# A change to a kernel

A Trainium2 kernel in Tile. Each change is traced through the code before it is run; then its result is given, and at the end why.

## The inputs

From the reference program:

~~~python
D_MODEL = 1024
BATCH = 1
SEQ = 512
DEPTH = 2
HEAD_DIM = 64
D_FF = 2816
ROPE_THETA = 10000.0
NORM_EPS = 1e-6
NEG_INF = -1e30
A_HEADS = 4
A_VDIM = 2 * HEAD_DIM
A_OUT = A_HEADS * A_VDIM
A_QBLOCK = 128
A_SIZES = (2 * A_HEADS * HEAD_DIM, 2 * A_HEADS * HEAD_DIM, A_OUT)
A_COLS = sum(A_SIZES)
B_HEADS = 8
B_DIM = B_HEADS * HEAD_DIM
B_W_RANK = 64
B_A_RANK = 64
B_G_RANK = 128
B_GN_EPS = 64e-5
B_SIZES = (B_DIM, B_DIM, B_DIM, B_W_RANK, B_A_RANK, B_G_RANK)
B_COLS = sum(B_SIZES)
AB_COLS = A_COLS + B_COLS
C_HEADS = 8
C_KV_GROUPS = 2
C_HPG = C_HEADS // C_KV_GROUPS
C_OUT = C_HEADS * HEAD_DIM
C_KVW = C_KV_GROUPS * HEAD_DIM
CMP_BLOCK = 32
CMP_STRIDE = 16
CMP_HIDDEN = 256
SLC_BLOCK = 64
N_SELECT = 16
WINDOW = 512
C_QBLOCK = 64
FORCE_BONUS = 1e4
C_SIZES = (C_OUT, C_KVW, C_KVW, C_KVW, C_KVW, C_KVW, C_KVW, 3 * C_HEADS)
C_COLS = sum(C_SIZES)
D_HEADS = 4
D_QK = 64
D_V = 128
D_OUT = D_HEADS * D_V
D_CHUNK = 64
D_CONV = 4
D_COLS = sum(D_SIZES)
~~~

The reference program's inputs, by name, type and shape:

~~~text
x: float32 [1, 512, 1024]
ffa_norm: float32 [2, 1024]
ffa_gate: float32 [2, 1024, 2816]
ffa_up: float32 [2, 1024, 2816]
ffa_down: float32 [2, 2816, 1024]
mix_norm: float32 [2, 1024]
ffb_norm: float32 [2, 1024]
ffb_gate: float32 [2, 1024, 2816]
ffb_up: float32 [2, 1024, 2816]
ffb_down: float32 [2, 2816, 1024]
ab_w_in: float32 [1, 1024, 3328]
ab_w_out: float32 [1, 1024, 1024]
diff_lam: float32 [1, 4, 64]
diff_subln: float32 [1, 128]
rwkv_mu: float32 [1, 1792]
rwkv_w0: float32 [1, 512]
rwkv_w2: float32 [1, 64, 512]
rwkv_a0: float32 [1, 512]
rwkv_a2: float32 [1, 64, 512]
rwkv_g2: float32 [1, 128, 512]
rwkv_kk: float32 [1, 512]
rwkv_ka: float32 [1, 512]
rwkv_rk: float32 [1, 8, 64]
rwkv_lnw: float32 [1, 512]
rwkv_lnb: float32 [1, 512]
cd_w_in: float32 [1, 1024, 2848]
cd_w_out: float32 [1, 1024, 1024]
nsa_pe_k: float32 [1, 32, 64]
nsa_w1_k: float32 [1, 2048, 256]
nsa_w2_k: float32 [1, 256, 64]
nsa_pe_v: float32 [1, 32, 64]
nsa_w1_v: float32 [1, 2048, 256]
nsa_w2_v: float32 [1, 256, 64]
mlstm_conv_w: float32 [1, 4, 512]
mlstm_conv_b: float32 [1, 512]
mlstm_ig_b: float32 [1, 4]
mlstm_fg_b: float32 [1, 4]
mlstm_norm: float32 [1, 512]
final_norm: float32 [1024]
~~~

## The kernel

This version passes the check below. Parts that the changes do not touch are left out, as marked.

~~~python
import math
from contextlib import ExitStack, contextmanager, nullcontext
import numpy as np
import concourse.bass as bass
import concourse.tile as tile
from concourse import mybir
F32 = mybir.dt.float32
FR = mybir.dt.float32r
BF = mybir.dt.bfloat16
AF = mybir.ActivationFunctionType
ALU = mybir.AluOpType
AX = mybir.AxisListType
P = 128
T = 512
NT = T // P
D = 1024
KD = D // P
DFF = 2816
NF = DFF // P
HF = NF // 2
EPS = 1e-6
NEG = -1e30
LC = 64
NCH = T // LC
EH = math.exp(-0.5)
N_CMP = 31
LEVELS = (2, 4, 8, 16)
def _rope(pos):
    inv = (10000.0 ** (-np.arange(0, 64, 2, dtype=np.float32) / 64)).astype(np.float32)
    ang = np.asarray(pos, np.float32)[:, None] * inv[None, :]
    ang = np.concatenate([ang, ang], axis=-1).astype(np.float32)
    sgn = np.concatenate([-np.ones(32, np.float32), np.ones(32, np.float32)])
    cos, sin = np.cos(ang).T, np.sin(ang).T
    return np.tile(cos, (2, 1)), np.tile(sin, (2, 1)), np.tile(sin * sgn[:, None], (2, 1))
def _pack(parts):
    cols, at = [], {}
    n = 0
    for name, a in parts:
        a = np.asarray(a, np.float32).reshape(P, -1)
        at[name] = (n, a.shape[1])
        n += a.shape[1]
        cols.append(a)
    return np.ascontiguousarray(np.concatenate(cols, axis=1)), at
def _constants():
    p = np.arange(P)
    c128 = np.arange(P)
    s, t = (p % LC)[:, None], np.arange(LC)[None, :]
    main = [
        ("ident", np.eye(P)),
        ("ones", np.ones((P, P))),
        ("causal", np.where(c128[None, :] <= p[:, None], 0.0, NEG)),
        ("causal_t", np.where(p[:, None] <= c128[None, :], 0.0, NEG)),
    ]
    cos, sin, sins = _rope(np.arange(T))
    rope = [("cos", cos), ("sin", sins)]
    rwkv = [
        ("blk", (p[:, None] // LC == c128[None, :] // LC)),
        ("score", np.concatenate([s < t, s <= t], axis=1)),
        ("x1", (t % 2 == 1) & (s == t - 1)),
        ("eye2", s == t),
        ("lev", np.stack([(t // b % 2 == 1) & (s // b == t // b - 1) for b in LEVELS], axis=1)),
        ("reset", np.tile((np.arange(T) % LC != 0), (P, 1))),
    ]
    end = 16 * np.arange(N_CMP) + 31
    ccos, csin, _ = _rope(end)
    tok = np.arange(NT)[None, :, None] * P + p[:, None, None]
    valid = np.zeros((P, NT, 32), bool)
    valid[:, :, :N_CMP] = end[None, None, :] <= tok
    nsa = [
        ("ccos", np.concatenate([ccos, np.zeros((P, 1))], axis=1)),
        ("csin", np.concatenate([csin, np.zeros((P, 1))], axis=1)),
        ("cadd", np.where(valid, 0.0, NEG)),
        ("cmul", valid),
    ]
    return {"main": _pack(main), "rope": _pack(rope), "rwkv": _pack(rwkv), "nsa": _pack(nsa)}
CONST = _constants()
HALF = (slice(0, 64), slice(64, 128))
LAM0 = 0.8 - 0.6 * math.exp(-0.3 * 0)
H64 = lambda ap: ap.rearrange("p (c t) -> p c t", t=LC)
BUFS = {
    "": {"raw": 3, "wsp": 3, "tmp": 3},
    "ffn": {"xi": NT, "xn": 2, "g": 2, "u": 2, "hhi": HF, "hlo": HF},
    "m0": {"rkv": 4, "wag": 2, "tr": 4, "pc": 2, "AR": 2, "Sr0": 2, "Sr1": 2, "X": 3, "Y": 2, "w1": 2, "S": 7, "Sq": 2,
           "bonus": 1, "dq": 1, "dk": 1, "sm_m": 4, "sm_e": 2, "smT": 1, "z": 4, "ss": 2, "junk": 1},
    "m1": {"mqk": 4, "og": 4, "pair": 2, "mz": 3, "pe": 2, "pe_raw": 2, "nqs": 2, "nk": 2, "nkl": 2, "nv": 2, "ce": 2, "cst": 2, "nz": 3, "ethi": 2,
           "etlo": 2, "sm_m": 2, "sm_e": 5, "mvt": 1, "junk": 2},
}
BANKS = {"mm": 2, "s": 2, "t": 2, "ov": 1, "ms": 1}
TURNS = ("mm", "s", "t", "ov", "mm", "s", "t", "ms")
STREAMS0 = {"mm": "mm", "pi": "s", "s": "t", "pc": "ov", "py": "ms", "aux": "ms"}
STREAMS1 = {"aux": "ms", **{n: n for n in BANKS}}
AHEAD = {"inv": 200, "chain": 700}
AHEAD1 = {"k": 20, "comp": 100, "head": 50}
ORDER0 = [("in", 0), ("prep", 0), ("in", 1), ("inv", 0), ("din", 0), ("in", 2), ("chain", 0), ("inv", 1), ("attn", 0),
          ("chain", 1), ("in", 3), ("inv", 2), ("chain", 2), ("din", 1), ("out", 0), ("attn", 1), ("din", 2), ("attn", 2),
          ("din", 3), ("inv", 3), ("attn", 3), ("out", 1), ("out", 2), ("chain", 3), ("out", 3)]
ORDER1 = [("v", 0), ("kvc", 0), ("k", 0), ("q", 0), ("q", 1), ("comp", 0), ("gates", 0), ("v", 1), ("q", 2),
          ("q", 3), ("og", 0), ("k", 1), ("nsa", 3), ("qk", 0), ("qk", 1), ("qk", 2), ("nsa", 2), ("og", 1), ("og", 2),
          ("qk", 3), ("og", 3), ("act", 0), ("val", 0), ("head", 0), ("nsa", 1), ("val", 1), ("head", 1), ("nsa", 0), ("val", 2),
          ("head", 2), ("val", 3), ("head", 3), ("outc", 0), ("outm", 0)]
OUT_LAST = ORDER1[-1][0]
SCALE_DVE = ((1, 1), (3, 1))
class Trunk:
    def __init__(self, ctx, tc, a):
        self.tc, self.nc, self.a = tc, tc.nc, a
        nc = self.nc
        pool = lambda name, bufs, **kw: ctx.enter_context(tc.tile_pool(name=name, bufs=bufs, **kw))
        self.cp = pool("cp", 1)
        self.xp = pool("xp", KD)
        self.xwp = pool("xwp", KD)
        self.raw = pool("raw", BUFS[""]["raw"])
        self.wsp = pool("wsp", BUFS[""]["wsp"])
        self.tmp = pool("tmp", BUFS[""]["tmp"])
        self.ps = pool("ps", 1, space=bass.MemoryType.PSUM)
        self.x, self.vecs = [None] * KD, {}
        self.xw = [None] * KD
        self.rstd = None
        self.table, self.looked_up = None, []
        self.norm_next = True
        arr, at = CONST["main"]
        main = self.cp.tile([P, arr.shape[1]], F32, name="c_main")
        self.main = lambda name: main[:, at[name][0]:at[name][0] + P]
        self.ident, self.ones, self.causal_t = self.main("ident"), self.main("ones"), self.main("causal_t")
        self.load_main = lambda c0, c1: nc.sync.dma_start(main[:, c0:c1], a["c_main"][:, c0:c1])
        self.eps = self.cp.tile([P, 1], F32, name="eps")
        nc.vector.memset(self.eps, EPS)
        self.identb = self.cp.tile([P, P], BF, name="identb")
        self.causal = self.cp.tile([P, 2 * P], BF, name="causal")
    @contextmanager
    def phase(self, name, streams):
        with self.tc.tile_pool(name=name, bufs=1, reuse_waits="tile") as pool:
            self.pool, self.streams, self.turn, self.bufs = pool, streams, 0, BUFS[name]
            yield pool
    def psum(self, stream="mm"):
        if isinstance(self.streams, dict):
            tag = self.streams[stream]
        elif stream == "aux":
            tag = TURNS[-1]
        else:
            tag = self.streams[self.turn % len(self.streams)]
            self.turn += 1
        return self.ps.tile([P, T], F32, name="ps", tag="ps_" + tag, bufs=BANKS[tag])
    def temp(self):
        return self.tmp.tile([P, T], F32, name="t", tag="t")
    def tile(self, name, shape=(P, T), dt=F32):
        return self.pool.tile(list(shape), dt, name=name, bufs=self.bufs.get(name, 1))
    def behind(self, ins, before):
        for b in before:
            self.tc.add_manual_dep(ins.ins, b.ins.name, mybir.DependencyInfo(
                mybir.DependencyClass.NoSync, mybir.DependencyReason.DATA), reason="table")
        return ins
    def act(self, *args, **kw):
        ins = self.nc.scalar.activation(*args, **kw)
        if self.table is not None:
            self.behind(ins, [self.table])
        self.looked_up.append(ins)
    def use_table(self, name):
        load = self.nc.scalar.preload_act_table_set(name)
        self.table = self.behind(load, self.looked_up)
        self.looked_up = []
    def log_exp_table(self):
        self.use_table("natural_log_exp_and_others")
    def load_const(self, pool, name):
        arr, at = CONST[name]
        t = pool.tile([P, arr.shape[1]], F32, name=f"c_{name}")
        self.nc.sync.dma_start(t, self.a[f"c_{name}"])
        return {k: t[:, o:o + n] for k, (o, n) in at.items()}, at
    def load_vectors(self, rows, dma):
        nc = self.nc
        total = sum(n for _, _, n in rows)
        vr = self.tile("vr", (total, P))
# ... lines 172 to 177 left out
        vecs = self.cp.tile([P, total], F32, name="vecs_" + rows[0][0])
# ... lines 179 to 202 left out
    def vec(self, name, i):
        return self.vecs[name][:, i:i + 1]
    def mm3(self, out, w, x, start, stop):
        mm = self.nc.tensor.matmul
        mm(out, w[0], x[0], start=start, stop=False)
        mm(out, w[0], x[1], start=False, stop=False)
        mm(out, w[1], x[0], start=False, stop=stop)
    def weights(self, srcs, shape):
        nc = self.nc
        n = shape[0] * shape[1]
        view = lambda t: t[:, :n].rearrange("p (k c) -> p k c", k=shape[0])
        raw = self.raw.tile([P, D], F32, name="wraw")
# ... lines 215 to 219 left out
        hi = self.wsp.tile([P, D], FR, name="whi")
        lo = self.wsp.tile([P, D], FR, name="wlo")
# ... lines 222 to 224 left out
    def column_weights(self, w, *cols):
        if len(cols) == 1 and isinstance(cols[0], int):
            cols = ((0, cols[0], P),)
        return self.weights([(o, w[:, c:c + n].rearrange("(k p) c -> p k c", p=P)) for o, c, n in cols], (KD, P))
    def split_x(self, src, k, scale=None):
        nc = self.nc
        hi = self.xwp.tile([P, T], FR, name="xhi", tag="xhi")
        lo = self.xwp.tile([P, T], FR, name="xlo", tag="xlo")
        if scale is None:
            nc.scalar.activation(hi, src, AF.Copy)
            nc.vector.tensor_sub(lo, src, hi.bitcast(F32))
        else:
            nc.scalar.activation(hi, src, AF.Copy, scale=scale)
            nc.vector.scalar_tensor_tensor(lo, src, scale, hi.bitcast(F32), op0=ALU.mult, op1=ALU.subtract)
        return hi, lo
    def set_x(self, k, xt, norm=None):
        nc = self.nc
        self.x[k], self.norm_next = xt, norm is not None
        if norm is not None:
            self.xw[k] = self.split_x(xt, k, norm(k))
        self.add_square(k)
        if k == KD - 1 and norm is not None:
            self.set_rstd()
    def add_square(self, k):
        nc = self.nc
        sq = self.temp()
        nc.scalar.activation(sq, self.x[k], AF.Square)
        if k == 0:
            self.acc = sq
        else:
            (nc.gpsimd if self.norm_next else nc.vector).tensor_add(self.acc, self.acc, sq)
    def set_rstd(self):
        nc = self.nc
        p = self.psum("aux")
        with self.tc.high_priority(-20):
            nc.tensor.matmul(p, self.ones, self.acc, start=True, stop=True)
        s = self.temp()
        self.act(s, p, AF.Sqrt, bias=self.eps, scale=1.0 / D)
        self.rstd = self.cp.tile([P, T], F32, name="rstd")
        nc.vector.reciprocal(self.rstd, s)
    def load_x(self, norm, first=()):
        nc, a = self.nc, self.a
        self.load_main(0, P)
        xs = [self.tile("xi", (P, D)) for t in range(NT)]
# ... lines 269 to 276 left out
        def keep(k):
            self.x[k] = self.xp.tile([P, T], F32, name="x")
            nc.scalar.activation(self.x[k], ps[k], AF.Copy)
# ... lines 280 to 287 left out
    def after_load(self):
        nc = self.nc
        self.load_main(P, 4 * P)
        for k in range(KD):
            self.add_square(k)
        self.set_rstd()
        nc.vector.tensor_copy(self.identb, self.ident)
        nc.vector.memset(self.causal[:, :P], 0.0)
        nc.vector.tensor_copy(self.causal[:, P:], self.main("causal"))
        self.late_vectors()
    def ffn(self, wg, wu, wd, norm, load=None, out=None):
        nc = self.nc
        with self.phase("ffn", TURNS if load is None else TURNS[:-1]):
            if load is not None:
                self.load_x(load, (wg, wu))
            for half in range(2):
                hs = []
                for i in range(HF):
# ... lines 306 to 315 left out
                    g = self.tile("g")
                    nc.vector.tensor_mul(g, pg, self.rstd)
                    self.act(g, g, AF.Silu)
                    u = self.tile("u")
                    nc.vector.tensor_mul(u, pu, self.rstd)
                    nc.vector.tensor_mul(u, u, g)
                    hi, lo = self.tile("hhi", dt=FR), self.tile("hlo", dt=FR)
# ... lines 323 to 345 left out
    def project(self, *cols):
        w = self.column_weights(self.w_in, *cols)
        p = self.psum("mm")
        for k in range(KD):
            self.mm3(p, (w[0][:, k], w[1][:, k]), self.xw[k], k == 0, k == KD - 1)
        return p
    def scaled(self, name, *cols, scale=None):
        p = self.project(*cols)
        t = self.tile(name) if name else self.temp()
        if scale is None:
            self.nc.vector.tensor_mul(t, p, self.rstd)
        else:
            self.nc.vector.scalar_tensor_tensor(t, p, scale, self.rstd, op0=ALU.mult, op1=ALU.mult)
        return t
    def out_project(self, w, rows, outs, last, norm, ring=None):
        nc = self.nc
        os_, ws = [], []
        if ring:
            ohi, olo = [self.tile(ring, (P, 2, T), FR).rearrange("p a t -> p (a t)") for _ in range(2)]
        else:
            ohi = self.wsp.tile([P, D], FR, name="whi")
            olo = self.wsp.tile([P, D], FR, name="wlo")
# ... lines 368 to 401 left out
    def rope(self, t, out):
        nc = self.nc
        sw = self.temp()
        for b in range(4):
            nc.sync.dma_start(sw[b * 32:b * 32 + 32, :], t[(b ^ 1) * 32:(b ^ 1) * 32 + 32, :])
        nc.vector.tensor_mul(sw, sw, self.trig["sin"])
        nc.vector.tensor_mul(out, t, self.trig["cos"])
        nc.vector.tensor_add(out, out, sw)
        return out
    def to_tokens(self, t, out, stream, rows=P):
        nc = self.nc
        p = self.psum(stream)
        for i in range(NT):
            nc.tensor.transpose(p[:, i * rows:(i + 1) * rows], t[:rows, i * P:(i + 1) * P], self.ident[:rows, :rows])
        nc.scalar.activation(out, p[:, :NT * rows].rearrange("p (a b) -> p a b", b=rows), AF.Copy)
        return out
    def to_columns(self, toks, stream):
        p = self.psum(stream)
        for i, t in enumerate(toks):
            self.nc.tensor.transpose(p[:, i * P:(i + 1) * P], t, self.ident)
        return p
    def softmax_rows(self, score, G, i, z):
# ... lines 424 to 426 left out
        if i < 2:
            nc.tensor.matmul(s[:, :G * n], self.identb, self.causal[:, None, 2 * P - n:].to_broadcast([P, G, n]),
                             start=True, stop=False)
            for j in range(G):
                score(s[:, j * n:(j + 1) * n], j, False, j == G - 1)
        else:
            score(s[:, :n], 0, True, False)
            nc.tensor.matmul(s[:, i * P:n], self.identb, self.causal[:, P:], start=False, stop=True)
        m = self.tile("sm_m", (P, 4))
        nc.vector.tensor_reduce(m[:, :G], s[:, :G * n].rearrange("p (h t) -> p h t", t=n), AX.X, ALU.max, negate=True)
        e = self.tile("sm_e")
        for j in range(G):
            self.act(e[:, j * n:(j + 1) * n], s[:, j * n:(j + 1) * n], AF.Exp, bias=m[:, j:j + 1], accum_out=z[:, j:j + 1])
        return e
    def transpose_rows(self, e, n, stream):
        nc = self.nc
        p = self.psum(stream)
        for j in range(n):
            nc.tensor.transpose(p[:, j * P:(j + 1) * P], e[:, j * P:(j + 1) * P], self.ident)
        t = self.tile("smT", (P, NT, P))
        nc.vector.tensor_copy(t[:, :n, :].rearrange("p a b -> p (a b)"), p[:, :n * P])
        return t
    def mix0(self, norm):
        a = self.a
        self.w_in, w_out = a["ab_w_in"][0], a["ab_w_out"][0]
        with self.phase("m0", STREAMS0):
# ... lines 453 to 456 left out
            self.dkl = [self.tile("dkl", (P, 2, T), FR)]
            for t in self.dkl:
                for c in range(2):
                    self.nc.gpsimd.memset(t[HALF[1 - c], c, :].bitcast(F32), 0.0)
            low = self.rwkv_low()
            for step, i in ORDER0:
# ... lines 463 to 483 left out
    def shifted(self, c0, row, name):
        nc = self.nc
        p = self.project(c0)
        pr = self.tile("pr", (P, T + 1))
        nc.vector.memset(pr[:, 0:1], 0.0)
        nc.vector.tensor_mul(pr[:, 1:], p, self.rstd)
        t = self.temp()
        nc.scalar.activation(t, pr[:, :T], AF.Copy, scale=self.vec("mu", row))
        out = self.tile(name)
        nc.vector.scalar_tensor_tensor(out, pr[:, 1:], self.mu1[:, row:row + 1], t, op0=ALU.mult, op1=ALU.add)
        return out
    def rwkv_low(self):
        nc = self.nc
        self.mu1 = self.tile("mu1", (P, 14))
        nc.vector.tensor_scalar(self.mu1, self.vecs["mu"], -1.0, 1.0, op0=ALU.mult, op1=ALU.add)
        self.gneps = self.tile("gneps", (P, 2))
        nc.vector.memset(self.gneps[:, 0:1], 64e-5)
        nc.vector.memset(self.gneps[:, 1:2], 1e-12)
        wa = self.shifted(6 * T, 12, "wa")
        gl = self.shifted(6 * T + P, 13, "gl")
        self.act(wa[:64, :], wa[:64, :], AF.Tanh)
        self.act(gl, gl, AF.Sigmoid)
        return wa, gl
    def rwkv_in(self, hp):
        return {"in": [self.shifted((3 + i) * T + hp * P, 4 * i + hp, "rkv") for i in range(3)]}
    def rwkv_prep(self, hp, R, low):
        nc = self.nc
        mm = nc.tensor.matmul
# ... lines 512 to 515 left out
        wag = R["wag"] = self.tile("wag", (P, 2, P))
# ... lines 517 to 519 left out
        p = self.psum("pi")
        mm(p, wag[:64, 0, :], wa[:64, :], start=True, stop=True)
        sig = self.tile("tr")
        self.act(sig, p, AF.Sigmoid, bias=self.vec("w0", hp))
        p = self.psum("pi")
        mm(p, wag[64:, 0, :], wa[64:, :], start=True, stop=True)
        av = self.tile("tr")
        self.act(av, p, AF.Sigmoid, bias=self.vec("a0", hp))
        yield
        self.log_exp_table()
        s = self.tile("tr")
        nc.vector.tensor_tensor_scan(s, K0["reset"], sig, 0.0, ALU.mult, ALU.add)
        end = H64(s)[:, :, LC - 1:LC]
        pc = R["pc"] = self.tile("pc", (P, NCH))
        self.act(pc, end.rearrange("p c o -> p (c o)"), AF.Exp, scale=-EH)
        d = self.tile("tr")
        nc.vector.tensor_sub(H64(d), H64(s), end.to_broadcast([P, NCH, LC]))
        AR = R["AR"] = self.tile("AR", (P, NCH, P))
        BK = R["BK"] = self.tile("BK", (P, NCH, P))
# ... lines 539 to 543 left out
        sq = s
        nc.scalar.activation(sq, k, AF.Square, scale=self.vec("kk", hp))
        p = self.psum("pi")
        mm(p, K0["blk"], sq, start=True, stop=True)
        yield
        self.act(sq, p, AF.Ln, bias=self.gneps[:, 1:2])
# ... lines 550 to 552 left out
        nc.vector.tensor_mul(sq, sq, av)
        for j, h in enumerate(HALF):
            nc.vector.tensor_mul(BK[h, :, 64 * j:64 * j + 64], H64(sq)[h], H64(d)[h])
        nc.vector.tensor_scalar(av, av, 1.0, self.vec("ka", hp), op0=ALU.subtract, op1=ALU.mult)
        nc.vector.scalar_tensor_tensor(k, av, 1.0, k, op0=ALU.add, op1=ALU.mult)
        for j, h in enumerate(HALF):
            nc.vector.tensor_mul(BK[h, :, 64 - 64 * j:128 - 64 * j], H64(k)[h], H64(d)[h])
        yield
        nc.vector.scalar_tensor_tensor(r, r, self.vec("rk", hp), k, op0=ALU.mult, op1=ALU.mult)
        p = self.psum("pi")
        mm(p, K0["blk"], r, start=True, stop=True)
        bonus = R["bonus"] = self.tile("bonus")
        nc.vector.tensor_mul(bonus, p, v)
    def rwkv_inverse(self, R):
        nc = self.nc
        mm = nc.tensor.matmul
        K0 = self.k0
        AR, BK = R["AR"], R["BK"]
# ... lines 571 to 574 left out
        for j in range(2):
            Sa.append(self.tile(f"Sa{j}", square))
            Sr.append(self.tile(f"Sr{j}", square))
        for q in range(2):
            ps = [self.psum("pi") for _ in HALF]
            for c in range(4):
                for p, h in zip(ps, HALF):
                    mm(p[:, c * P:(c + 1) * P], BK[h, 4 * q + c, :], AR[h, 4 * q + c, :], start=True, stop=True)
            for j, p in enumerate(ps):
                for i, t in enumerate((Sa[j], Sr[j])):
# ... lines 585 to 587 left out
        A, X, Y = [self.tile(n, square) for n in "AXY"]
        for j, h in enumerate(HALF):
            nc.vector.transpose(flat(A)[h], flat(Sa[j])[h])
            nc.vector.tensor_mul(X[h], Sa[j][h], bc(K0["x1"])[h])
        nc.vector.tensor_add(X, X, bc(K0["eye2"]))
        nc.vector.transpose(flat(Y), flat(X))
        def products(lhs, rhs):
            p = self.psum("pi")
            for c in range(NCH):
                for h in HALF:
                    mm(p[h, c * LC:(c + 1) * LC], lhs[h, c, :], rhs[h, c, :], start=True, stop=True)
            return H64(p)
        for li in range(len(LEVELS)):
            yield
            p = products(A, X)
            W = self.tile("W", square)
            nc.vector.tensor_mul(W, p, bc(K0["lev"][:, li * LC:(li + 1) * LC]))
            p = products(Y, W)
            X2, Y2 = self.tile("X", square), self.tile("Y", square)
            nc.vector.tensor_add(X2, X, p)
            nc.vector.transpose(flat(Y2), flat(X2))
            X, Y = X2, Y2
# ... lines 610 to 612 left out
        Q = self.tile("W", square)[:, :, :32]
        p = self.psum("pi")
        for c in range(NCH):
            for j in range(2):
                mm(p[hi[j], c * 32:(c + 1) * 32], Sa[j][lo[j], c, 32:], Y[lo[j], c, :32], start=True, stop=True)
        nc.vector.tensor_copy(Q[hi[0]], half(p, hi[0]))
        nc.scalar.activation(Q[hi[1]], half(p, hi[1]), AF.Copy)
        p = self.psum("pi")
        for c in range(NCH):
            for j in range(2):
                mm(p[lo[j], c * 32:(c + 1) * 32], Q[hi[j], c, :], X[hi[j], c, 32:], start=True, stop=True)
        nc.vector.tensor_copy(X[lo[0], :, 32:], half(p, lo[0]))
        nc.scalar.activation(X[lo[1], :, 32:], half(p, lo[1]), AF.Copy)
        R["X"] = X
    def rwkv_chain(self, hp, R, low):
        nc = self.nc
        mm = nc.tensor.matmul
# ... lines 630 to 633 left out
        BT = self.tile("BT", (P, NCH, P))
# ... lines 635 to 639 left out
        UV = self.tile("UV", (P, NCH, P))
        vs = self.tile("BV").rearrange("p (m o t) -> p m o t", o=2, t=LC)
# ... lines 642 to 653 left out
        for c in range(NCH):
            for j, h in enumerate(HALF):
                kr = HALF[1 - j]
                mm(p[h, c * LC:(c + 1) * LC], Sa[j][kr, c, :], UV[kr, c, 64 * j:64 * j + 64], start=True, stop=True)
        BV = self.tile("BV")
        nc.scalar.activation(BV, p, AF.Copy)
        S, Ss = None, []
        for c in range(NCH):
            w1 = BV[:, c * LC:(c + 1) * LC]
            if S is not None:
                pw = self.psum("pc")
                for j, h in enumerate(HALF):
                    mm(pw[h, :64], AR[h, c, :LC], S[h, :], start=True, stop=True)
                w2 = self.tile("w1", (P, LC))
                nc.vector.tensor_add(w2, pw[:, :64], w1)
                w1 = w2
            pu = self.psum("pc")
            for j, h in enumerate(HALF):
                mm(pu[h, :64], X[h, c, :], w1[h, :], start=True, stop=True)
            nc.vector.tensor_copy(UV[:64, c, :64], pu[:64, :64])
            nc.scalar.activation(UV[64:, c, 64:], pu[64:, :64], AF.Copy)
            if c < NCH - 1:
                ps = self.psum("pc")
                for j, h in enumerate(HALF):
                    mm(ps[h, :64], BT[:, c, 64 * j:64 * j + 64], UV[:, c, 64 * j:64 * j + 64], start=True, stop=True)
                S2 = self.tile("S", (P, LC))
                decay = pc[:, c + 1:c + 2]
                if S is None:
                    nc.vector.tensor_scalar(S2, ps[:, :64], decay, None, op0=ALU.mult)
                else:
                    sd = self.tile("Sq", (P, LC))
# ... lines 685 to 687 left out
                S = S2
        py = self.psum("py")
        for c in range(NCH):
            for j, h in enumerate(HALF):
                mm(py[h, c * LC:(c + 1) * LC], UV[:, c, 64 * j:64 * j + 64], Sr[j][:, c, :], start=c == 0, stop=False,
                   skip_group_check=True)
        for c in range(1, NCH):
            for h in HALF:
                mm(py[h, c * LC:(c + 1) * LC], Ss[c - 1][h, :], AR[h, c, LC:], start=False, stop=c == NCH - 1,
                   skip_group_check=True)
        y, q = self.tile("BV"), self.tile("W", (P, NCH, LC)).rearrange("p c x -> p (c x)")
        nc.scalar.activation(y, py, AF.Copy)
        p = self.psum("pc")
        mm(p, K0["blk"], y, start=True, stop=True)
        nc.vector.scalar_tensor_tensor(y, p, -1.0 / 64, y, op0=ALU.mult, op1=ALU.add)
        nc.scalar.activation(q, y, AF.Square)
        p = self.psum("pc")
        mm(p, K0["blk"], q, start=True, stop=True)
        self.act(q, p, AF.Ln, bias=self.gneps[:, 0:1], scale=1.0 / 64)
        self.act(q, q, AF.Exp, scale=-0.5)
        nc.vector.scalar_tensor_tensor(y, y, self.vec("lnw", hp), q, op0=ALU.mult, op1=ALU.mult)
        nc.vector.scalar_tensor_tensor(y, y, self.vec("lnb", hp), R["bonus"], op0=ALU.add, op1=ALU.add)
        p = self.psum("pc")
        mm(p, R["wag"][:, 1, :], gl, start=True, stop=True)
        out = self.tile("ob")
        nc.vector.tensor_mul(out, p, y)
        return out
    def diff_lambda(self):
# ... lines 716 to 719 left out
        ls = self.tile("ls", (P, 2))
# ... lines 721 to 723 left out
        self.nlam = self.tile("nlam", (P, 1))
        nc.vector.tensor_sub(self.nlam, ls[:, 1:2], ls[:, 0:1])
        nc.vector.tensor_scalar(self.nlam, self.nlam, -LAM0, None, op0=ALU.add)
        self.sub8 = self.tile("sub8", (P, 1))
        nc.vector.tensor_scalar(self.sub8, self.vec("subln", 0), 1.0 - LAM0, None, op0=ALU.mult)
    def diff_in(self, h):
# ... lines 730 to 732 left out
        q = self.tile("dq", (P, 2, T), FR)
        for c, rows in enumerate(HALF):
            nc.scalar.activation(q[rows, c, :], t[rows], AF.Copy)
            nc.vector.tensor_sub(q[HALF[1 - c], c, :], t[rows], q[rows, c, :].bitcast(F32))
        t = self.scaled(None, T + h * P)
        t = self.rope(t, t)
        k, kl = self.tile("dk", (P, 2, T), FR), self.dkl[0]
        for c, rows in enumerate(HALF):
            for r in HALF:
                nc.scalar.activation(k[r, c, :], t[rows], AF.Copy)
            nc.vector.tensor_sub(kl[rows, c, :], t[rows], k[rows, c, :].bitcast(F32))
        v = self.to_tokens(self.scaled(None, 2 * T + h * P), self.tile("vtok", (P, NT, P)), "s")
        return q, k, kl, v
    def diff_attend(self, q, k, kl, v):
        nc = self.nc
        mm = nc.tensor.matmul
        on = self.tile("on", (P, NT, P))
        for i in range(NT):
            n = (i + 1) * P
            z = self.tile("z", (P, 2))
            def score(c):
                def emit(out, j, start, stop):
                    mm(out, q[:, c, i * P:n], k[:, c, :n], start=start, stop=False)
                    mm(out, q[:, c, i * P:n], kl[:, c, :n], start=False, stop=stop)
                return emit
            e0, e1 = [self.softmax_rows(score(c), 1, i, z[:, c:c + 1]) for c in range(2)]
# ... lines 759 to 767 left out
            ss = self.tile("ss", (P, 1))
            nc.scalar.activation(on[:, i, :], po[:, :P], AF.Square, accum_out=ss)
            self.act(ss, ss, AF.Ln, bias=self.eps, scale=1.0 / P)
            self.act(ss, ss, AF.Exp, scale=-0.5)
            nc.vector.tensor_scalar(on[:, i, :], po[:, :P], ss, None, op0=ALU.mult)
        p = self.to_columns([on[:, i, :] for i in range(NT)], "s")
        out = self.tile("oa")
        nc.vector.tensor_scalar(out, p, self.sub8, None, op0=ALU.mult)
        return out
    def mix1(self, norm):
        a = self.a
        self.w_in, w_out = a["cd_w_in"][0], a["cd_w_out"][0]
        with self.phase("m1", STREAMS1):
            self.k1, _ = self.load_const(self.pool, "nsa")
            self.trig, _ = self.load_const(self.pool, "rope")
            N, M = {"q": self.tile("nq", (P, 4, T))}, {}
            N["out"], N["blk"] = self.tile("oc", (P, 4, T)), self.tile("blk", (P, 4, P))
            self.nc.gpsimd.memset(N["blk"], 0.0)
            for step, i in ORDER1:
                with self.tc.high_priority(AHEAD1[step]) if AHEAD1.get(step) else nullcontext():
                    self.mix1_step(step, i, N, M, w_out, norm)
    def mix1_step(self, step, i, N, M, w_out, norm):
# ... lines 790 to 803 left out
        elif step == "nsa":
            self.nsa_rows(N, i)
        elif step == "qk":
            M["qk", i] = self.mlstm_in(i)
        elif step == "og":
            M["og", i] = self.scaled("og", 2336 + i * P)
        elif step == "act":
            self.use_table("silu_and_others")
            for t in (M["qk", j] for j in range(4)):
                self.act(t, t, AF.Silu)
            self.use_table("sigmoid_and_others")
            for t in (M["og", j] for j in range(4)):
                self.act(t, t, AF.Sigmoid)
            self.log_exp_table()
        elif step == "val":
            M["vt", i] = self.mlstm_values(i)
        elif step == "head":
            M["om", i] = self.mlstm_head(i, M["gates"], [M["qk", j] for j in range(4)], M["vt", i], M["og", i])
        elif step == "outm":
            parts = [self.halves(self.tile("pair", (P, 2, T), FR)) for _ in range(2)], [[self.tile("mqk", dt=FR)] for _ in range(4)]
            self.out_project4(w_out, T, P, [M["om", k] for k in range(4)], parts, OUT_LAST == step, norm)
        else:
            parts = [[self.halves(self.tile(n, shape, FR)) for _ in range(2)]
                     for n, shape in (("nv", (P, NT, 2, 2, 64)), ("nk", (P, 2, T)))]
            self.out_project4(w_out, 0, 64, [N["out"][:, k] for k in range(4)], parts, OUT_LAST == step, norm)
    def halves(self, t):
        names = " ".join("abcd"[:len(t.shape) - 1])
        t = t.rearrange(f"p {names} -> p ({names})")
        return [t[:, :T], t[:, T:]]
    def mix1_gates(self):
        nc, a = self.nc, self.a
        g = self.scaled(None, (0, 1280, 24), (32, 2328, 4), (64, 2332, 4))
        bias = self.tile("gbias", (P, 1))
        nc.sync.dma_start(bias[32:36, :], a["mlstm_ig_b"].rearrange("o h -> h o"))
        nc.sync.dma_start(bias[64:68, :], a["mlstm_fg_b"].rearrange("o h -> h o"))
        self.act(g[:24, :], g[:24, :], AF.Sigmoid)
        gt = self.to_tokens(g, self.tile("gt", (P, NT, 24)), "s", rows=24)
        li, lf = self.temp()[:4, :], self.temp()[:4, :]
        y, b = self.tile("pm", (P, T + 3))[:4, :T], self.tile("dm")[:4, :]
        m = self.tile("fm", (4, T))
        nc.vector.tensor_scalar(li, g[32:36, :], bias[32:36, :], None, op0=ALU.add)
        nc.vector.tensor_scalar(y, g[64:68, :], bias[64:68, :], None, op0=ALU.add)
        nc.scalar.activation(lf, y, AF.Abs)
        self.log_exp_table()
        self.act(lf, lf, AF.Exp, scale=-1.0)
        self.act(lf, lf, AF.Ln, bias=1.0)
        nc.vector.scalar_tensor_tensor(lf, y, 0.0, lf, op0=ALU.min, op1=ALU.subtract)
        nc.vector.memset(y, 1.0)
        nc.vector.tensor_tensor_scan(b, y, lf, 0.0, ALU.mult, ALU.add)
        nc.vector.tensor_sub(li, li, b)
        nc.vector.tensor_tensor_scan(m, li, li, 0.0, ALU.max, ALU.max)
        nc.vector.tensor_add(b, b, m)
        ccol = self.to_tokens(li, self.tile("ccol", (P, NT, 4)), "s", rows=4)
        mcol = self.to_tokens(b, self.tile("mcol", (P, NT, 4)), "s", rows=4)
        self.act(mcol, mcol, AF.Exp, scale=-1.0)
        return gt, m, ccol, mcol
    def mlstm_in(self, i):
        nc = self.nc
        p = self.project(1304 + i * P)
        pr = self.tile("pm", (P, T + 3))
        nc.vector.memset(pr[:, :3], 0.0)
        nc.vector.tensor_mul(pr[:, 3:], p, self.rstd)
        t = self.tile("mqk")
        nc.scalar.activation(t, pr[:, :T], AF.Identity, scale=self.vec("cw", i), bias=self.vec("cb", i))
        for j in range(1, 4):
            nc.vector.scalar_tensor_tensor(t, pr[:, j:j + T], self.vec("cw", 4 * j + i), t, op0=ALU.mult, op1=ALU.add)
        return t
    def mlstm_values(self, h):
        v = self.scaled(None, 1816 + h * P)
        vt = self.tile("mvt", (P, NT, P + 1))
        self.nc.vector.memset(vt[:, :, P:], 1.0)
        self.to_tokens(v, vt[:, :, :P], "ms")
        return vt
    def mlstm_head(self, h, gates, qk, vt, og):
        nc = self.nc
        mm = nc.tensor.matmul
        _, m, ccol, mcol = gates
        rows = HALF[h % 2]
        q, k = qk[h // 2][rows], qk[2 + h // 2][rows]
        p = self.psum("ms")
        mm(p, self.ident[:4, h:h + 1].to_broadcast([4, P]), m, start=True, stop=True)
        pm = self.tile("pm", (P, T + 3))[:, :T]
        nc.scalar.activation(pm, p, AF.Copy)
        dm = self.tile("dm")
        nc.vector.tensor_sub(dm.rearrange("p (a b) -> p a b", b=P), pm.rearrange("p (a b) -> p a b", b=P),
                             self.causal_t[:, None, :].to_broadcast([P, NT, P]))
        ws = []
        for r in range(NT):
            s0 = r * P
            if r % 2 == 0:
                pair = self.tile("pair", (P, 2, T))
            w = pair[:, r % 2]
            c = ccol[:, r, h:h + 1]
            self.act(w[:, s0:s0 + P], dm[:, s0:s0 + P], AF.Exp, bias=c, scale=-1.0)
            if r < NT - 1:
                self.act(w[:, s0 + P:], pm[:, s0 + P:], AF.Exp, bias=c, scale=-1.0)
            p = self.psum("ms")
            mm(p[:, s0:], k[:, s0:s0 + P], q[:, s0:], start=True, stop=True)
            nc.vector.scalar_tensor_tensor(w[:, s0:], p[:, s0:], 0.125, w[:, s0:], op0=ALU.mult, op1=ALU.mult)
            ws.append(w)
        hn = self.tile("hn", (P, NT, P))
        z = self.tile("mz", (P, 2, NT))
        for s in range(NT):
            p = self.psum("ms")
            for r in range(s + 1):
                mm(p[:, :P + 1], ws[r][:, s * P:(s + 1) * P], vt[:, r, :], start=r == 0, stop=r == s)
            zs = z[:, 0, s:s + 1]
            nc.scalar.activation(zs, p[:, P:P + 1], AF.Abs)
            nc.vector.tensor_max(zs, zs, mcol[:, s, h:h + 1])
            nc.vector.reciprocal(zs, zs)
            nc.vector.tensor_scalar(hn[:, s, :], p[:, :P], zs, None, op0=ALU.mult)
            junk = self.tile("junk", (P, P))
            nc.scalar.activation(junk, hn[:, s, :], AF.Square, accum_out=z[:, 1, s:s + 1])
        self.act(z[:, 1, :], z[:, 1, :], AF.Ln, bias=self.eps, scale=1.0 / P)
        self.act(z[:, 1, :], z[:, 1, :], AF.Exp, scale=-0.5)
        nc.vector.tensor_mul(hn, hn, z[:, 1, :][:, :, None].to_broadcast([P, NT, P]))
        p = self.to_columns([hn[:, s, :] for s in range(NT)], "ms")
        nc.vector.scalar_tensor_tensor(og, p, self.vec("mn", h), og, op0=ALU.mult, op1=ALU.mult)
        return og
    def compress(self, zts, buf):
        nc, a = self.nc, self.a
        zs = buf.rearrange("p (w m g n) -> p w m g n", w=2, m=16, g=2)
        w1 = []
        for w_, (zt, side) in enumerate(zip(zts, "kv")):
            z2 = self.tile("pair", (P, 2, T))
            nc.scalar.activation(z2[:64, 0, :], zt[:64, :], AF.Copy)
            nc.sync.dma_start(z2[64:, 0, :T - 1], zt[:64, 1:])
            nc.sync.dma_start(z2[:64, 1, :], zt[64:, :])
            nc.scalar.activation(z2[64:, 1, :T - 1], zt[64:, 1:], AF.Copy)
            pe = self.tile("pe", (P, 16))
            pr = self.tile("pe_raw", (16, P))
            nc.sync.dma_start(pr, a[f"nsa_pe_{side}"][0].rearrange("(m o) d -> m (o d)", o=2))
            p = self.psum("ms")
            nc.tensor.transpose(p[:, :16], pr, self.ident[:16, :16])
            nc.vector.tensor_copy(pe, p[:, :16])
            for m in range(16):
                nc.vector.tensor_scalar(zs[:, w_, m, :, :N_CMP], z2[:, :, 2 * m:2 * m + 16 * (N_CMP - 1) + 1:16],
                                        pe[:, m:m + 1], None, op0=ALU.add)
            w1.append(a[f"nsa_w1_{side}"][0].rearrange("(m p) c -> p m c", p=P))
        ph = self.psum("ov")
        for m0 in range(0, 16, 4):
            ws = []
            for w_ in range(2):
                ws.append(self.tile("nkl", (P, 2, T)).rearrange("p g t -> p (g t)").rearrange("p (m c) -> p m c", m=4))
                nc.sync.dma_start(ws[w_], w1[w_][:, m0:m0 + 4, :])
            for m in range(4):
                for w_, rows in enumerate(HALF):
                    nc.tensor.matmul(ph[rows, :2 * P], zs[:, w_, m0 + m].rearrange("p g n -> p (g n)"), ws[w_][:, m, :],
                                     start=m0 + m == 0, stop=m0 + m == 15)
        both = self.tile("hn", (P, NT, P)).rearrange("p a b -> p (a b)")
        hx, hr = both[:, :2 * P], both[:, 2 * P:]
        nc.scalar.activation(hx, ph[:, :2 * P], AF.Copy)
        nc.scalar.activation(hr, ph[:, :2 * P], AF.Square)
        nc.vector.tensor_scalar(hr, hr, 0.044715, 1.0, op0=ALU.mult, op1=ALU.add)
        nc.vector.tensor_mul(hr, hr, hx)
        nc.vector.tensor_scalar(hr, hr, -40.0, None, op0=ALU.max)
        self.act(hr, hr, AF.Exp, scale=-2.0 * math.sqrt(2.0 / math.pi))
        nc.vector.tensor_scalar(hr, hr, 1.0, None, op0=ALU.add)
        nc.vector.reciprocal(hr, hr)
        nc.vector.tensor_mul(hr, hr, hx)
        p = self.psum("ms")
        for i in range(2):
            nc.tensor.transpose(p[:, i * P:(i + 1) * P], hr[:, i * P:(i + 1) * P], self.ident)
        hid = self.tile("hid", (P, 2, 2, 64))
        nc.vector.tensor_copy(hid.rearrange("p i w c -> p (i w c)"), p[:, :2 * P])
        return hid
    def nsa_compress(self, N):
        nc, a = self.nc, self.a
        mm = nc.tensor.matmul
        w2 = self.tile("w2", (P, 2, 3, 64))
        nc.sync.dma_start(w2[:, :, 0, :], a["nsa_w2_k"][0].rearrange("(i p) d -> p i d", p=P))
        nc.sync.dma_start(w2[:, :, 2, :], a["nsa_w2_v"][0].rearrange("(i p) d -> p i d", p=P))
        nc.vector.tensor_scalar(w2[:, :, 1, :32], w2[:, :, 0, 32:], -1.0, None, op0=ALU.mult)
        nc.vector.tensor_copy(w2[:, :, 1, 32:], w2[:, :, 0, :32])
        hid = N["c"][:, :, 0]
        p = self.psum("ms")
        for w_ in range(2):
            for g in range(2):
                for i in range(2):
                    mm(p[64 * g:64 * g + 64, w_ * 32:w_ * 32 + N_CMP], w2[:, i, w_, :], hid[:, i, g * 32:g * 32 + N_CMP],
                       start=i == 0, stop=i == 1)
        kcmp = self.tile("kcmp", (P, 2, N_CMP))
        nc.vector.tensor_mul(kcmp[:, 0, :], p[:, :N_CMP], self.k1["ccos"][:, :N_CMP])
        nc.vector.tensor_mul(kcmp[:, 1, :], p[:, 32:32 + N_CMP], self.k1["csin"][:, :N_CMP])
        nc.vector.tensor_add(kcmp[:, 0, :], kcmp[:, 0, :], kcmp[:, 1, :])
        hid = N["c"][:, :, 1]
        p = self.psum("ms")
        for h in range(4):
            for g in range(2):
                for i in range(2):
                    mm(p[32 * h:32 * h + N_CMP, g * 64:g * 64 + 64], hid[:, i, g * 32:g * 32 + N_CMP], w2[:, i, 2, :],
                       start=i == 0, stop=i == 1, tile_position=(0, 32 * h))
        vcmp = self.tile("vcmp", (P, 2, 2, 64), FR)
        nc.vector.memset(vcmp.bitcast(F32), 0.0)
        for h in range(4):
            r = slice(32 * h, 32 * h + N_CMP)
            self.stack_parts(vcmp[r], p[r, :P].rearrange("p (g e) -> p g e", g=2))
        N["kcmp"], N["vcmp"] = kcmp, vcmp
    def stack_parts(self, out, p):
        self.nc.scalar.activation(out[..., 0, :], p, AF.Copy)
        self.nc.vector.tensor_sub(out[..., 1, :], p, out[..., 0, :].bitcast(F32))
    def split_rows(self, p, name, shape):
        hi, lo = [self.tile(name + n, shape, FR) for n in ("hi", "lo")]
        self.nc.scalar.activation(hi, p, AF.Copy)
        self.nc.vector.tensor_sub(lo, p, hi.bitcast(F32))
        return hi, lo
    def nsa_values(self, t):
        p = self.psum("t")
        for i in range(NT):
            self.nc.tensor.transpose(p[:, i * P:(i + 1) * P], t[:, i * P:(i + 1) * P], self.ident)
        v = self.tile("nv", (P, NT, 2, 2, 64), FR)
        self.stack_parts(v, p.rearrange("p (a g d) -> p a g d", a=NT, g=2))
        return v
    def nsa_keys(self, t):
        nc = self.nc
        t = self.rope(t, t)
        hi = self.temp().bitcast(FR)
        nc.scalar.activation(hi, t, AF.Copy)
        k, lo = self.tile("nk", (P, 2, T), FR), self.tile("nkl", (P, 2, T), FR)
        for g, rows in enumerate(HALF):
            nc.gpsimd.memset(lo[HALF[1 - g], g, :].bitcast(F32), 0.0)
            nc.vector.tensor_sub(lo[rows, g, :], t[rows], hi[rows].bitcast(F32))
        for g in range(2):
            for rows in HALF:
                nc.gpsimd.dma_start(k[rows, g, :], hi[HALF[g]])
        return k, lo
    def nsa_queries(self, N, i, g):
        nc = self.nc
        q = N["q"][HALF[g], :, i * P:(i + 1) * P]
        out = self.tile("nqs", (P, 4, P), FR)
        nc.scalar.activation(out[HALF[g]], q, AF.Copy)
        nc.vector.tensor_sub(out[HALF[1 - g]], q, out[HALF[g]].bitcast(F32))
        return out
    def nsa_rows(self, N, i):
        nc = self.nc
        mm = nc.tensor.matmul
        flat = lambda v: v.rearrange("p s d -> p (s d)")
        cmp = self.nsa_compressed(N, i)
        for g in range(2):
            po = self.psum("ov")
            for part in cmp[g]:
                mm(po, flat(N["vcmp"][:, g]), part, start=part is cmp[g][0], stop=False)
            q = self.nsa_queries(N, i, g)
            for b in range(2):
                self.nsa_selected(N, b, i, g, q, po)
            out = N["out"][HALF[g], :, i * P:(i + 1) * P]
            po = po.rearrange("p (h q) -> p h q", q=P)
            nc.scalar.activation(out, po[64:], AF.Copy)
            nc.vector.tensor_add(out, out, po[:64])
    def nsa_selected(self, N, b, i, g, q, po):
        nc = self.nc
        mm = nc.tensor.matmul
# ... lines 1056 to 1058 left out
        G = max(1, NT // (i + 1))
        es = []
        for h in range(0, 4, G):
            hh = 4 * g + h
            z = self.tile("nz", (P, 4))[:, :G]
            def score(out, j, start, stop):
                mm(out, q[:, h + j, :], k[:, g, :n], start=start, stop=False)
                mm(out, q[:, h + j, :], kl[:, g, :n], start=False, stop=stop)
            e = self.softmax_rows(score, G, i, z)
            nc.vector.reciprocal(z, z)
# ... lines 1069 to 1076 left out
        for j in range(i + 1):
# ... lines 1078 to 1081 left out
            for part in parts:
                mm(po, vv[:, j, g].rearrange("p s d -> p (s d)"), part, start=False, stop=b == 1 and j == i and part is parts[1])
    def nsa_compressed(self, N, i):
        nc = self.nc
        mm = nc.tensor.matmul
# ... lines 1087 to 1089 left out
        e = self.tile("ce", (P, 8, N_CMP))
        bc = lambda t, n=8: t[:, i * 32:i * 32 + N_CMP][:, None, :].to_broadcast([P, n, N_CMP])
        for g in range(2):
            p = self.psum("s")
            p3 = p[:, :P].rearrange("p (h n) -> p h n", n=32)
            for h in range(4):
                mm(p3[:, h, :N_CMP], q[HALF[g], h, cols], kcmp[HALF[g], 0, :], start=True, stop=True)
            nc.vector.tensor_add(e[:, 4 * g:4 * g + 4], p3[:, :, :N_CMP], bc(self.k1["cadd"], 4))
        st = self.tile("cst", (P, 2, 8))
# ... lines 1099 to 1116 left out
    def finish_part(self, k):
        nc = self.nc
        if k == 0:
            self.xo = self.tile("xo", (P, NT, D))
        xn = self.tile("xn")
        nc.scalar.activation(xn, self.x[k], AF.Copy, scale=self.vec("fin", k))
        p = self.psum()
        for t in range(NT):
            nc.tensor.transpose(p[:, t * P:(t + 1) * P], xn[:, t * P:(t + 1) * P], self.ident)
        nc.vector.tensor_copy(self.xo[:, :, k * P:(k + 1) * P], p.rearrange("p (t f) -> p t f", t=NT))
    def finish(self, out):
        nc = self.nc
        p = self.psum("aux")
        for t in range(NT):
            nc.tensor.matmul(p[:, t:t + 1], self.acc[:, t * P:(t + 1) * P], self.ones[:, :1], start=True, stop=True)
        r = self.tile("fr", (P, NT))
        self.act(r, p[:, :NT], AF.Sqrt, bias=self.eps, scale=1.0 / D)
# ... lines 1134 to 1141 left out
def tile_trunk(tc, a, out):
    with ExitStack() as ctx:
        tr = Trunk(ctx, tc, a)
        norm = lambda name, layer: (lambda k: tr.vec(name, KD * layer + k))
        for layer in range(2):
            tr.ffn(a["ffa_gate"][layer], a["ffa_up"][layer], a["ffa_down"][layer], norm("mix", layer),
                   norm("ffa", 0) if layer == 0 else None)
            (tr.mix0, tr.mix1)[layer](norm("ffb", layer))
            tr.ffn(a["ffb_gate"][layer], a["ffb_up"][layer], a["ffb_down"][layer], norm("ffa", 1) if layer == 0 else None,
                   out=out if layer == 1 else None)
_INS = ['x', 'ffa_norm', 'ffa_gate', 'ffa_up', 'ffa_down', 'mix_norm', 'ffb_norm', 'ffb_gate', 'ffb_up', 'ffb_down',
# ... lines 1153 to 1156 left out
_OUTS = [((1, 512, 1024), 'float32')]
def kernel(**inputs):
# ... lines 1159 to 1161 left out
    from concourse.bass_utils import run_bass_kernel_spmd as _run
    nc = _bacc.Bacc("TRN2", target_bir_lowering=False, num_devices=1)
    arrays, aps = {}, {}
    given = {name: np.ascontiguousarray(inputs[name]) for name in _INS}
    given.update({f"c_{name}": arr for name, (arr, _) in CONST.items()})
    for name, a in given.items():
        arrays[f"in_{name}_dram"] = a
        aps[name] = nc.dram_tensor(f"in_{name}_dram", a.shape, _mybir.dt.from_np(a.dtype), kind="ExternalInput").ap()
    (shape, dtype), = _OUTS
    out = nc.dram_tensor("out_0_dram", shape, _mybir.dt.from_np(np.dtype(dtype)), kind="ExternalOutput").ap()
# ... lines 1172 to 1176 left out
~~~

## The check

Each version is built for the chip and then run in the instruction-level simulator with its race detector on. The run must end, and the outputs must be finite and agree with the reference within bounds. A version can fail by a data race, a semaphore race, a deadlock, NaN or inf, wrong values, a read of memory that it has not written, or a refusal by the build. The simulator fills memory that was never written with NaN and refuses most reads of bytes that still belong to an earlier tile. Tile gives a tile its slot at its first write; tiles of one tag take their slots in the order in which the code first writes them, while other ready work may be reordered; a deadlock over slots is found when the kernel is built.

## Change 1, to the kernel above

~~~diff
--- before.py
+++ after.py
@@ -83,7 +83,7 @@
     "m0": {"rkv": 4, "wag": 2, "tr": 4, "pc": 2, "AR": 2, "Sr0": 2, "Sr1": 2, "X": 3, "Y": 2, "w1": 2, "S": 7, "Sq": 2,
            "bonus": 1, "dq": 1, "dk": 1, "sm_m": 4, "sm_e": 2, "smT": 1, "z": 4, "ss": 2, "junk": 1},
     "m1": {"mqk": 4, "og": 4, "pair": 2, "mz": 3, "pe": 2, "pe_raw": 2, "nqs": 2, "nk": 2, "nkl": 2, "nv": 2, "ce": 2, "cst": 2, "nz": 3, "ethi": 2,
-           "etlo": 2, "sm_m": 2, "sm_e": 5, "mvt": 1, "junk": 2},
+           "etlo": 2, "sm_m": 2, "sm_e": 5, "mvt": 1},
 }
 BANKS = {"mm": 2, "s": 2, "t": 2, "ov": 1, "ms": 1}
 TURNS = ("mm", "s", "t", "ov", "mm", "s", "t", "ms")
@@ -878,8 +878,15 @@
         nc = self.nc
         mm = nc.tensor.matmul
         _, m, ccol, mcol = gates
-        rows = HALF[h % 2]
+        rows, other = HALF[h % 2], HALF[1 - h % 2]
         q, k = qk[h // 2][rows], qk[2 + h // 2][rows]
+        ks = self.tile("nqs", (P, 4, P), FR).rearrange("p h q -> p (h q)")
+        qh, ql = self.tile("mqh", dt=FR), self.tile("mql", dt=FR)
+        nc.scalar.activation(ks[rows], k, AF.Copy)
+        nc.vector.tensor_sub(ks[other], k, ks[rows].bitcast(F32))
+        for r in (rows, other):
+            nc.scalar.activation(qh[r], q, AF.Copy)
+            nc.vector.tensor_sub(ql[r], q, qh[rows].bitcast(F32))
         p = self.psum("ms")
         mm(p, self.ident[:4, h:h + 1].to_broadcast([4, P]), m, start=True, stop=True)
         pm = self.tile("pm", (P, T + 3))[:, :T]
@@ -898,7 +905,8 @@
             if r < NT - 1:
                 self.act(w[:, s0 + P:], pm[:, s0 + P:], AF.Exp, bias=c, scale=-1.0)
             p = self.psum("ms")
-            mm(p[:, s0:], k[:, s0:s0 + P], q[:, s0:], start=True, stop=True)
+            mm(p[:, s0:], ks[:, s0:s0 + P], qh[:, s0:], start=True, stop=False)
+            mm(p[:, s0:], ks[:, s0:s0 + P], ql[:, s0:], start=False, stop=True)
             nc.vector.scalar_tensor_tensor(w[:, s0:], p[:, s0:], 0.125, w[:, s0:], op0=ALU.mult, op1=ALU.mult)
             ws.append(w)
         hn = self.tile("hn", (P, NT, P))
@@ -912,8 +920,7 @@
             nc.vector.tensor_max(zs, zs, mcol[:, s, h:h + 1])
             nc.vector.reciprocal(zs, zs)
             nc.vector.tensor_scalar(hn[:, s, :], p[:, :P], zs, None, op0=ALU.mult)
-            junk = self.tile("junk", (P, P))
-            nc.scalar.activation(junk, hn[:, s, :], AF.Square, accum_out=z[:, 1, s:s + 1])
+            nc.scalar.activation(p[:, :P], hn[:, s, :], AF.Square, accum_out=z[:, 1, s:s + 1])
         self.act(z[:, 1, :], z[:, 1, :], AF.Ln, bias=self.eps, scale=1.0 / P)
         self.act(z[:, 1, :], z[:, 1, :], AF.Exp, scale=-0.5)
         nc.vector.tensor_mul(hn, hn, z[:, 1, :][:, :, None].to_broadcast([P, NT, P]))
@@ -964,13 +971,13 @@
         p = self.psum("ms")
         for i in range(2):
             nc.tensor.transpose(p[:, i * P:(i + 1) * P], hr[:, i * P:(i + 1) * P], self.ident)
-        hid = self.tile("hid", (P, 2, 2, 64))
+        hid = self.tile("mvt", (P, NT, P + 1)).rearrange("p a b -> p (a b)")[:, :256].rearrange("p (i w c) -> p i w c", i=2, w=2)
         nc.vector.tensor_copy(hid.rearrange("p i w c -> p (i w c)"), p[:, :2 * P])
         return hid
     def nsa_compress(self, N):
         nc, a = self.nc, self.a
         mm = nc.tensor.matmul
-        w2 = self.tile("w2", (P, 2, 3, 64))
+        w2 = self.tile("dm").rearrange("p (i w d) -> p i w d", i=2, w=4)
         nc.sync.dma_start(w2[:, :, 0, :], a["nsa_w2_k"][0].rearrange("(i p) d -> p i d", p=P))
         nc.sync.dma_start(w2[:, :, 2, :], a["nsa_w2_v"][0].rearrange("(i p) d -> p i d", p=P))
         nc.vector.tensor_scalar(w2[:, :, 1, :32], w2[:, :, 0, 32:], -1.0, None, op0=ALU.mult)
~~~

### Trace

1. The hunks in order.
- BUFS "m1": the entry "junk": 2 is removed.
- mlstm_head head: new `ks` on tag "nqs" (2 slots, [P,4,P] FR viewed as [P,512]). New tags "mqh" and "mql" (1 slot each, [P,512] FR). ScalarE copies and VectorE subtractions cross partition halves.
- Score product: one K=64 fp32 matmul becomes two K=128 float32r matmuls into bank "ms".
- The Square output moves from SBUF `junk` to PSUM `p[:, :P]`.
- compress: `hid` moves to tag "mvt" (1 slot), as a view of 256 columns.
- nsa_compress: `w2` moves to tag "dm" (1 slot), viewed as [P,2,4,64].

2. Values of the split. For h=0, rows=0:64 and other=64:128; q is `qk[0][0:64]` and k is `qk[2][0:64]`. `ks[0:64]` = khi and `ks[64:128]` = k − khi. In the loop, r=rows writes `qh[0:64]` and then `ql[0:64]`; r=other writes `qh[64:128]` and `ql[64:128] = q − qh[rows]`. All 128 partitions and 512 columns of the three tiles are written before the matmuls. The first matmul gives khi·qhi + klo·qhi, and the second adds khi·qlo + klo·qlo. The sum is k·q. For h=1 and h=3 the halves swap, and the contraction over 128 partitions gives the same sum.

3. Legality of the new elementwise operands. In `tensor_sub(ks[other], k, ks[rows]...)` both SBUF inputs start at partition rows.start. In `tensor_sub(ql[r], q, qh[rows]...)` both inputs also start at rows.start. The Trainium skill, "VectorE: DVE Perf Modes", ties both the refusal and the hang to two inputs with different starts, so neither condition arises here. Only outputs shift, by 64 partitions, to starts 0 or 64. Every matmul operand is produced into an FR-typed tile, and lhsT and rhs are both FR.

4. The matmul shapes. r=0: out `p[:, 0:512]`, N=512, one bank. r=1: N=384. r=2: N=256. r=3: `p[:, 384:]`, N=128. lhsT is [128,128] each time. The first matmul has start=True and clears the written-bits of the bank, then sets them on its columns. The second covers the same columns with start=False and accumulates. Each r takes a fresh `self.psum("ms")` tile, so no other group is open in that tile. All widths are even; the Trainium skill does not say more on float32r output limits.

5. Tag "nqs", 2 slots. Is a slot held while `ks` waits? Write order follows ORDER1: nsa 3 (2 tiles), nsa 2 (2), head 0 `ks`, nsa 1 (2), head 1 `ks`, nsa 0 (2), head 2, head 3. A `ks` is released after its r=3 matmuls. Those need bank "ms", `dm`, `pm` and `pair`, all held by earlier steps or by the same head. An nsa query tile is released after the score matmuls of its own nsa_rows. `ks` of head 0 is the 5th tile and needs the 3rd (nsa 2, g=0) released, which is earlier work. The g=1 tile of nsa 1 is the 7th and needs `ks` of head 0 or the g=0 tile of nsa 1 released, again earlier work. Every wait points backward in program order. Part of nsa_selected is left out. "mqh" and "mql" pass from head h to head h+1 after the r=3 matmuls in the same way.

6. Tag "mvt", 1 slot, now also holds `hid`. Its readers are `N["c"][:, :, 0]` and `N["c"][:, :, 1]` in nsa_compress. The lines that set `N["c"]` and call compress are left out. The step ("comp", 0) stands at position 6 of ORDER1 and ("val", 0) at position 23. So `hid` is the first "mvt" tile and `vt` of head 0 waits for matmuls that stand far earlier. The view takes `[:, :256]` of 4×129 = 516 columns, so flattened (i w c) it is contiguous. `tensor_copy(hid..., p[:, :2 * P])` writes all 256 columns. The reads `hid[:, i, g*32:g*32+31]` stay inside them. Columns 256..515 are never read under this name.

7. Tag "dm", 1 slot, now also holds `w2`. Users in program order: `w2` (comp), `b` (gates, position 7), then `dm` of heads 0 to 3. Could `b` need the slot while `w2` waits on gates? `w2` is released after the kcmp and vcmp matmuls, which need `hid` and bank "ms". mix1_gates uses streams "mm" and "s" and temps, and comes after comp. Nothing in nsa_compress depends on gates. The first write of `w2` is a DMA and the first write of `b` is the scan, and these keep code order for the tag. If `w2` takes its slot early, it blocks only later steps. The priority 100 on "comp" does not turn any of these waits forward.

8. Contents of `w2`. 512 = 2×4×64. w=0 and w=2 come from DMAs with 64-element runs and an i stride of 256. w=1 is written in two 32-column halves. The reads are `w2[:, i, w_, :]` for w_ = 0 and 1, and `w2[:, i, 2, :]`. w=3 is neither written nor read.

9. The Square into PSUM. For s=0..3, the order on `p` is: matmuls write columns 0..128, ScalarE Abs reads column 128, VectorE `tensor_scalar(hn[:, s, :], p[:, :P], ...)` reads 0..127, and ScalarE Square writes 0..127. Can the write meet the VectorE read in the bank? The Square reads `hn[:, s, :]`, the output of that same VectorE instruction, so it waits for completion. The Abs precedes it through the `zs` chain. The output is fp32, and the Trainium skill, "PSUM — Partial Sum Buffer", allows ScalarE 4-byte writes there and says such writes leave the written-bits alone. The next "ms" tile waits for the release, which now includes the Square. It opens with `start=r == 0`, or with transposes after s=3, and so overwrites. Nothing reads the squares. `accum_out` still goes to SBUF `z[:, 1, s]`.

10. Removed waits. The `junk` tile ordered only Squares against each other on ScalarE. Each Square now writes its own PSUM tile and its own `z` column. If a left-out line still uses "junk" in m1, it falls back to one slot.

11. Space per partition. Added: mqh 2048 + mql 2048 = 4096 bytes. Removed: junk 2×512 = 1024, hid 1024, w2 1536, together 3584 bytes. The "mvt" slot stays 2080 bytes, "dm" 2048 and "nqs" 2048 each. The net growth is 512 bytes. The total cannot be formed because tiles are declared in left-out lines, and the sharing of tags suggests that the budget is tight.

12. Weighing. No certain fault was found. The values close in step 2, and the slot waits all point backward in steps 5 to 7. The riskiest new access is the ScalarE write to `p[:, :P]`, which is closed by its read of `hn[:, s, :]` from the preceding `tensor_scalar`. The remaining risks are a refusal for space over the 512 extra bytes, then a slot cycle through left-out lines. The forecast is a pass.

Verdict before the run: it passes the check (chance of passing: 72 in 100).

### Result

The version passed the check. It also gave the right result on a Trainium2 chip.

## Why change 1 passed

A near version read memory that it had not written, or went out of bounds:

~~~text
RuntimeError: Attempt to read data for sbuf tensor mqh_13616 (id: 1932) accessed memory that's potentially conflicting with
  - mqh_13217 (line 146, 
~~~

From that version to this one:

~~~diff
--- before.py
+++ after.py
@@ -885,5 +885,5 @@
         nc.scalar.activation(ks[rows], k, AF.Copy)
         nc.vector.tensor_sub(ks[other], k, ks[rows].bitcast(F32))
-        for r in HALF:
+        for r in (rows, other):
             nc.scalar.activation(qh[r], q, AF.Copy)
             nc.vector.tensor_sub(ql[r], q, qh[rows].bitcast(F32))
~~~

The easiest place to break is the split of `q` in `mlstm_head`. Both trips of the loop read `qh[rows]` in `nc.vector.tensor_sub(ql[r], q, qh[rows].bitcast(F32))`, but each trip writes only `qh[r]`. The rule comes from the code: `qh[rows]` must be written before the first subtraction. `for r in (rows, other):` makes the first trip write exactly that half, for every head.

The near version has `for r in HALF:`, which always starts at partitions 0:64. For h=0 and h=2, rows is 0:64 and the order is the same. For h=1 and h=3, rows is 64:128: the first trip writes `qh[0:64]` and then reads `qh[64:128]`, which this tile has not yet written. Tag "mqh" is not in BUFS and has one slot, so those bytes still belong to the previous head's `qh`. The message names that pair: a read of `mqh_13616` conflicting with `mqh_13217`, likely head 1 against head 0. The check refuses such a read. On a chip (not run) `ql[0:64]` would be q minus head 0's high part, a wrong score.

The other new accesses hold: the Square into `p[:, :P]` reads `hn[:, s, :]` and so follows the VectorE read of that bank. The chip run also gave the right result.

The trace in hindsight. Step 2 decided it: it ran the loop with r=rows first, `qh[rows]` written before `ql`. It did so for h=0 only and closed h=1 and h=3 with "the halves swap", without noting that the loop order is what protects them; step 12 ranked the PSUM Square as riskier. The byte counts of step 11 recount to 4096 added, 3584 removed, 512 net. Steps 5 and 6 rested on left-out lines (nsa_selected, the call of compress, `N["c"]`), and step 11 could not form a total. The pass settles the space doubt, the slot cycle doubt and the float32r widths 512 to 128 of step 4.

To carry over. When a loop over partition halves writes `t[r]` but reads a fixed half `t[rows]` that depends on head parity, run the first trip for both parities and check that the fixed half is written first; with a one-slot tag the unwritten half still holds the previous tile.
